# A change to a kernel

A Trainium2 kernel in raw Bass. Each change is traced through the code before it is run; then its result is given, and at the end why.

## The inputs

From the reference program:

~~~python
D_MODEL = 1024
BATCH = 1
SEQ = 1024
DEPTH = 2
CHUNK = 64
CONV_WIDTH = 512
CONV_GROUPS = 8
CONV_K = 3
RWKV_WIDTH = 512
RWKV_HEAD = 64
RWKV_HEADS = RWKV_WIDTH // RWKV_HEAD
D_DECAY_LORA = 64
D_AAA_LORA = 64
D_GATE_LORA = 128
A_COLS = 3 * CONV_WIDTH
RWKV_COLS = 3 * RWKV_WIDTH + D_DECAY_LORA + D_AAA_LORA + D_GATE_LORA
EVEN_IN_COLS = A_COLS + RWKV_COLS
EVEN_MIX_WIDTH = CONV_WIDTH + RWKV_WIDTH
N_HEADS = 16
N_KV_HEADS = 2
GROUP = N_HEADS // N_KV_HEADS
HEAD_DIM = 64
WINDOW = 128
WINDOW_CHUNKS = WINDOW // CHUNK
BAND = WINDOW_CHUNKS * CHUNK
QKV_COLS = (N_HEADS + 2 * N_KV_HEADS) * HEAD_DIM
D_FF = 4 * D_MODEL
EPS = 1e-6
LNX_EPS = 64e-5
NEG_INF = -1e30
N_EVEN = (DEPTH + 1) // 2
N_ODD = DEPTH // 2
kernel_name = "hybrid_conv_rwkv7_swa_sink_encoder"
_drawn_inputs = setup_inputs
def setup_inputs(seed: int = 0) -> dict:
    key = jax.random.key(seed)
    ks = jax.random.split(key, 32)
    nrm = lambda k, shape, scale: jax.random.normal(k, shape, jnp.float32) * scale
    d = D_MODEL
    return {
        "x": nrm(ks[0], (BATCH, SEQ, d), 1.0),
        "norm_mix": 1.0 + nrm(ks[1], (DEPTH, d), 0.02),
        "norm_mlp": 1.0 + nrm(ks[2], (DEPTH, d), 0.02),
        "mlp_up": nrm(ks[3], (DEPTH, d, D_FF), d ** -0.5),
        "mlp_down": nrm(ks[4], (DEPTH, D_FF, d), D_FF ** -0.5),
        "w_in_ab": nrm(ks[5], (N_EVEN, d, EVEN_IN_COLS), d ** -0.5),
        "conv_w": nrm(ks[6], (N_EVEN, CONV_K, CONV_WIDTH), CONV_K ** -0.5),
        "shift_mu": jax.random.uniform(ks[7], (N_EVEN, RWKV_COLS), jnp.float32),
        "w0": jax.random.uniform(ks[8], (N_EVEN, RWKV_WIDTH), jnp.float32, -3.0, 1.0),
        "w_decay2": nrm(ks[9], (N_EVEN, D_DECAY_LORA, RWKV_WIDTH), 0.5 * D_DECAY_LORA ** -0.5),
        "a0": nrm(ks[10], (N_EVEN, RWKV_WIDTH), 0.1),
        "w_aaa2": nrm(ks[11], (N_EVEN, D_AAA_LORA, RWKV_WIDTH), 0.5 * D_AAA_LORA ** -0.5),
        "w_gate2": nrm(ks[12], (N_EVEN, D_GATE_LORA, RWKV_WIDTH), D_GATE_LORA ** -0.5),
        "k_k": 0.85 + nrm(ks[13], (N_EVEN, RWKV_WIDTH), 0.05),
        "k_a": 1.0 + nrm(ks[14], (N_EVEN, RWKV_WIDTH), 0.05),
        "r_k": nrm(ks[15], (N_EVEN, RWKV_HEADS, RWKV_HEAD), 0.1),
        "lnx_w": 1.0 + nrm(ks[16], (N_EVEN, RWKV_WIDTH), 0.02),
        "lnx_b": nrm(ks[17], (N_EVEN, RWKV_WIDTH), 0.02),
        "w_out_ab": nrm(ks[18], (N_EVEN, EVEN_MIX_WIDTH, d), EVEN_MIX_WIDTH ** -0.5),
        "w_qkv": nrm(ks[19], (N_ODD, d, QKV_COLS), d ** -0.5),
        "q_gain": 1.0 + nrm(ks[20], (N_ODD, HEAD_DIM), 0.02),
        "k_gain": 1.0 + nrm(ks[21], (N_ODD, HEAD_DIM), 0.02),
        "sinks": nrm(ks[22], (N_ODD, N_HEADS), 0.5),
        "w_o": nrm(ks[23], (N_ODD, N_HEADS * HEAD_DIM, d), (N_HEADS * HEAD_DIM) ** -0.5),
    }
def setup_inputs(seed=0):
    import zlib
    import numpy as np
    out = dict(_drawn_inputs(seed))
    spreads = {}
    factors = {'w_decay2': 3.162,
     'a0': 3.376,
     'k_k': 8.0,
     'k_a': 3.184,
     'lnx_w': 8.0,
     'lnx_b': 8.0,
     'q_gain': 8.0,
     'k_gain': 8.0,
     'sinks': 4.662}
    for name, (base, spread) in spreads.items():
        noise = np.random.default_rng([zlib.crc32(name.encode()), seed]).standard_normal(out[name].shape)
        drawn = base * np.exp(spread * noise) if base else spread * noise
        out[name] = __import__('jax').numpy.asarray(drawn.astype(out[name].dtype))
    for name, factor in factors.items():
        out[name] = (out[name] * factor).astype(out[name].dtype)
    return out
~~~

## The kernel

This version passes the check below. Parts that the changes do not touch are left out, as marked.

~~~python
from contextlib import ExitStack
import numpy as np
import concourse.bass as bass
from concourse import mybir
from concourse.alu_op_type import AluOpType as ALU
ACT = mybir.ActivationFunctionType
AXX = mybir.AxisListType.X
F32 = mybir.dt.float32
F32R = mybir.dt.float32r
P = 128
D = 1024
S = 1024
KD = D // P
HALF = 512
NT = S // P
RH = 64
# ... lines 17 to 23 left out
WIN = 192
# ... lines 25 to 29 left out
V_MIX, V_MLP, V_MU, V_W0, V_A0, V_KK, V_KA, V_RK, V_LW, V_LB, V_CW, V_QG, V_KG = (
    0, 16, 32, 46, 50, 54, 58, 62, 66, 70, 74, 86, 87)
V_ROWS = 88
# ... lines 33 to 36 left out
N_EARLY = 15
N_LATE = 5
H_FILL = {"in": 0, "out": 1, "mlp0": 2, "qkv": 3, "wo": 4, "mlp1": 5}
def shape_constants():
# ... lines 41 to 61 left out
    first = seen & (key >= RH)
    c[:, C_DIST + WIN:C_END] = np.where(first, dist, np.float32(1e34))
    return c
def hybrid_trunk(nc, x, norm_mix, norm_mlp, mlp_up, mlp_down, w_in_ab, conv_w, shift_mu, w0,
# ... lines 66 to 69 left out
    def at(name, shape, kb, dt=F32):
        return nc.alloc_sbuf_tensor_at(name, [P] + shape, dt, offset=base + int(kb * 1024))
    X = at("residual", [KD, S], 0)
    Hh = at("h_hi", [KD, S], 32, F32R)
    Hl = at("h_lo", [KD, S], 64, F32R)
    WR = at("w_raw", [2, 1024], 96)
    WH = at("w_hi", [2, 1024], 104, F32R)
    WL = at("w_lo", [2, 1024], 112, F32R)
# ... lines 78 to 80 left out
    B2R, M3R, M4R = at("b2_raw", [2, 2, HALF], 144), at("t3_raw", [2, HALF], 190.5), at("t4_raw", [2, HALF], 198.5)
    B2H = at("b2_hi", [2, 2, HALF], 136, F32R)
    B2L = at("b2_lo", [2, 2, HALF], 144, F32R)
    B11H, B11L = at("b11_hi", [2, HALF], 152, F32R), at("b11_lo", [2, HALF], 156, F32R)
    M1H, M1L = at("t1_hi", [2, HALF], 160, F32R), at("t1_lo", [2, HALF], 164, F32R)
    M2H, M2L = at("t2_hi", [2, HALF], 168, F32R), at("t2_lo", [2, HALF], 172, F32R)
    M3H, M3L = at("t3_hi", [2, HALF], 176, F32R), at("t3_lo", [2, HALF], 190.5, F32R)
    M4H, M4L = at("t4_hi", [2, HALF], 194.5, F32R), at("t4_lo", [2, HALF], 198.5, F32R)
# ... lines 89 to 91 left out
    ST0 = at("stage0", [S + 4], 176)
    ST1 = at("stage1", [S + 4], 180.25)
    ST2 = at("stage2", [S + 4], 184.5)
    CON = at("constants", [C_END], 189)
    LOR = at("lora_w", [3, 4 * P], 197)
    VT = at("vectors", [96], 203)
    SNK = at("sink_cols", [NQ], 203.375)
    NSNK = at("minus_sinks", [NQ], 203.4375)
    T6 = at("prep_t6", [4, P], 203.5)
    GS = at("decay_ends", [2, 2, 4], 205.5)
    GSR = at("decay_ends_raw", [2, 4], 205.625)
    T7 = at("prep_t7", [4, P], 205.75)
    NR = at("key_norms", [2 * NP_], 188.84375)
    VR = at("group_norms", [2 * NP_], 188.875)
# ... lines 106 to 113 stand in the diff
    YLC = at("diag_y", [8, 32], 46)
    MTC = at("diag_mt", [8, 32], 47)
    TOK = at("token_major", [3, 4 * P], 48)
    MTRB = at("mt_rb", [8, 2, P], 56)
    ARBK = at("a_r_b_k_dec", [2, 4, 4, P], 64)
    XLC = at("diag_x", [MASKED, 8, 32], 176)
# ... lines 120 to 129 left out
    Q = at("q_then_o", [KD, S], 120)
# ... lines 131 to 134 left out
    QST = at("q_tile", [2, KD, P], 32)
# ... lines 136 to 140 left out
    STA = at("softmax_stats", [2, 6, NQ], 90)
    with ExitStack() as ctx:
        PS = ctx.enter_context(nc.psum_tensor("ps", [P, 8, HALF], F32))
        def sem(name):
            return ctx.enter_context(nc.semaphore(name))
        w_load = [sem("w_load0"), sem("w_load1")]
        w_hi, w_lo = sem("w_hi_done"), sem("w_lo_done")
        acc_done = sem("acc_done")
# ... lines 149 to 155 stand in the diff
        x_tr, x_ev, x_gain = sem("x_transposed"), sem("x_evacuated"), sem("x_gained")
        block = ctx.enter_context(nc.Block())
        seq = {"act": sem("act_waited"), "pool": sem("pool_waited"), "dve": sem("dve_waited"), "pe": sem("pe_waited")}
        def waited(engine, name):
            engine.sem_inc(seq[name], 1)
        ident = CON[:, C_ID:C_ID + P]
        blk = CON[:, C_BLK:C_BLK + P]
        ones = CON[:, C_ONE:C_ONE + P]
        def vb(row, n=4, m=P):
            return VT[:, row:row + n].unsqueeze(2).to_broadcast([P, n, m])
        def over(ap, n):
            return ap.unsqueeze(1).to_broadcast([P, n, ap.shape[1]])
        def acc(a_slot, half=None):
            return (PS[:, 2 * a_slot:2 * a_slot + 2, :] if half is None
                    else PS[:, 2 * a_slot + half, :])
        def acc2(a_slot):
            return acc(a_slot).rearrange("p b n -> p (b n)")
# ... lines 173 to 178 left out
        def load_unit(sp, slot, u, src, k=8):
            sp.wait_ge(w_lo, u + 1)
            sp.dma_start(WR[:, slot].rearrange("p (k n) -> p k n", k=k), src).then_inc(w_load[slot], 16)
        def split_hi(act, slot, n, need):
            act.wait_ge(w_load[slot], 16 * n + 16)
            act.wait_ge(acc_done, need)
            nc.scalar.copy(WH[:, slot], WR[:, slot]).then_inc(w_hi, 1)
        def split_lo(dve, slot, u):
            dve.wait_ge(w_hi, u + 1)
            nc.vector.tensor_tensor(WL[:, slot], WR[:, slot], WH[:, slot].bitcast(F32),
                                    ALU.subtract).then_inc(w_lo, 1)
# ... lines 190 to 194 left out
        w_sum, s_hi, s_lo = sem("weight_sums"), sem("weight_sums_hi"), sem("weight_sums_lo")
# ... lines 196 to 205 left out
        def product(t, slot, a_slot, a_half, u, nk, step, off, xh, xl, ready=None, new_unit=True, between=None):
            if new_unit:
                t.wait_ge(w_lo, u + 3)
            t.wait_ge(acc_free[a_slot], a_half + 1)
            for k in range(nk):
                if between and k in between:
                    between[k]()
                if ready is not None:
                    t.wait_ge(ready[0], ready[1] + k + 1)
                w_h = WH[:, slot, k * step + off:k * step + off + P]
                w_l = WL[:, slot, k * step + off:k * step + off + P]
                for ww, xx in ((w_h, xh), (w_h, xl), (w_l, xh)):
                    first, last = k == 0 and ww is w_h and xx is xh, k == nk - 1 and ww is w_l
                    for half in range(2):
                        m = nc.tensor.matmul(acc(a_slot, half), ww,
                                             xx[:, k, half * HALF:(half + 1) * HALF],
                                             start=first, stop=last)
            m.then_inc(acc_done, 1)
        def dense_pe(t, name, units):
            u0, a0_ = STAGE[name]
            fill = H_FILL[name]
            with t.Fori(0, units // 2) as i:
                for j in range(2):
                    product(t, j, j, a0_ // 2 + i, u0 + 2 * i + j, 8, P, 0, Hh, Hl,
                            ready=(h_lo, 8 * fill) if j == 0 else None)
        class Track:
            def __init__(self, name, steps, start=0):
                self.sem, self.steps, self.next, self.start = sem(name), steps, 0, start
            def done(self, instruction, step):
                assert self.steps[self.next] == step, (self.steps[self.next], step)
                self.next = (self.next + 1) % len(self.steps)
                instruction.then_inc(self.sem, 1)
            def wait(self, engine, chunk, step):
                engine.wait_ge(self.sem, len(self.steps) * chunk + (self.start + self.steps.index(step) + 1))
# ... lines 240 to 251 left out
        half_done, half_staged = sem("last_up_half_done"), sem("last_up_half_staged")
        out_tr, out_st, out_dma = sem("out_transposed"), sem("out_staged"), [sem("out_dma0"), sem("out_dma1")]
        def out_part(t, j, ks):
            u0, a0_ = STAGE["out"]
            if ks[0] == 0:
                t.wait_ge(w_lo, u0 + j + 3)
                t.wait_ge(acc_free[j], a0_ // 2 + 1)
            for k in ks:
                t.wait_ge(h_lo, 8 * H_FILL["out"] + k + 1)
                w_h, w_l = WH[:, j, k * P:k * P + P], WL[:, j, k * P:k * P + P]
                for ww, xx in ((w_h, Hh), (w_h, Hl), (w_l, Hh)):
                    first, last = k == 0 and ww is w_h and xx is Hh, k == 7 and ww is w_l
                    for half in range(2):
                        m = nc.tensor.matmul(acc(j, half), ww, xx[:, k, half * HALF:(half + 1) * HALF],
                                             start=first, stop=last, skip_group_check=True)
            if ks[-1] == 7:
                m.then_inc(acc_done, 1)
        def out_pe_rest(t):
# ... lines 270 to 272 left out
            with t.Fori(1, 4) as i:
                for j in range(2):
                    product(t, j, j, a0_ // 2 + i, u0 + 2 * i + j, 8, P, 0, Hh, Hl)
        def out_transposes(t, k):
            chunk_done(t, "end", k)
            t.wait_ge(out_st, k + 1)
            for tile in range(NT):
                m = nc.tensor.transpose(bank(2 * (k % 2) + tile // 4)[:, tile % 4],
                                        X[:, k, tile * P:tile * P + P], ident)
            m.then_inc(out_tr, 1)
        acc_banks67 = PS[:, 6:8, :].rearrange("p b n -> p (b n)")
        def by_block(ap):
            return ap.rearrange("p (k m c) -> p k m c", k=4, m=2)
        def mlp_pe(t, l):
            u0, a0_ = STAGE[f"mlp{l}"]
            def up(g, j, between=None):
                product(t, j % 2, j % 2, a0_ // 2 + 2 * g + j // 2, u0 + 8 * g + j, 8, P, 0, Hh, Hl,
                        ready=(h_lo, 8 * H_FILL[f"mlp{l}"]) if j == 0 else None, between=between)
            def up_by_halves(g, j):
                slot = j - 2
                t.wait_ge(w_lo, u0 + 8 * g + j + 3)
                t.wait_ge(acc_free[slot], a0_ // 2 + 2 * g + 1 + 1)
                for half in (1, 0):
                    for k in range(8):
                        w_h, w_l = WH[:, slot, k * P:k * P + P], WL[:, slot, k * P:k * P + P]
                        for ww, xx in ((w_h, Hh), (w_h, Hl), (w_l, Hh)):
                            first, last = k == 0 and ww is w_h and xx is Hh, k == 7 and ww is w_l
                            m = nc.tensor.matmul(acc(slot, half), ww, xx[:, k, half * HALF:(half + 1) * HALF],
                                                 start=first, stop=last)
                    m.then_inc(half_done if half else acc_done, 1)
            def block_product(bank_n, wh, wl, bh, bl, new):
                for c in range(2):
                    for ww, xx in ((wh, bh), (wh, bl), (wl, bh)):
                        m = nc.tensor.matmul(PS[:, bank_n, :], ww[:, c], xx[:, c],
                                             start=new and c == 0 and ww is wh and xx is bh,
                                             stop=c == 1 and ww is wl, skip_group_check=True)
                return m
            def down(g, p, after):
                G, slot, x_bank, y_bank, z_bank = 8 * l + g, p % 2, 4 + p % 2, 6, 7
                ah, al = by_block(WH[:, slot]), by_block(WL[:, slot])
                sh, sl = WSH[:, slot], WSL[:, slot]
                def p4(q):
                    dn_dve.wait(t, G, f"p7_{q}")
                    op_lo.wait(t, G, "t4_1")
                    qh, ql = by_block(WH[:, q % 2]), by_block(WL[:, q % 2])
# ... lines 318 to 331 left out
                t.wait_ge(w_lo, u0 + 8 * g + 4 + p + 3)
# ... lines 333 to 360 left out
            def group(g, between, after=None):
                for j in range(2):
                    up(g, j, between if j == 0 else None)
# ... lines 364 to 367 left out
            group(0, norm_between(t, f"mlp{l}"))
            with t.Fori(1, NG - l) as g:
                group(g, None)
            if l == 1:
                group(NG - 1, None, out_transposes)
                out_transposes(t, KD - 2)
                out_transposes(t, KD - 1)
        sq_pool, sq_last, ss_add = sem("squares_pool"), sem("last_square"), sem("squares_added")
        ss_tok, rms_done, rinv_done = sem("sum_squares_tokens"), sem("rms_done"), sem("rms_inverted")
        rinv_tr, ri_done = sem("rms_inverse_transposed"), sem("rms_inverse_ready")
        x_sq = sem("x_squared")
        NORMS = {"in": 0, "mlp0": 1, "qkv": 2, "mlp1": 3}
        def chunk_done(engine, name, k):
            if name in ("qkv", "end"):
                last = f"p4_{k // 2}" if k % 2 else "p3_3" if k == 6 else f"p2_{k // 2}"
                dn_dve.wait(engine, NG - 1 if name == "qkv" else 2 * NG - 1, last)
            else:
                engine.wait_ge(acc_free[k % 2], (STAGE[name][1] - 8 + k) // 2 + 2)
        def residual_done(engine, name):
            chunk_done(engine, name, KD - 1)
        def norm_pool(pool, name):
            base = 13 * (NORMS[name] - 1)
            TT = nc.gpsimd.tensor_tensor
            for k in range(KD - 1):
# ... lines 392 to 394 left out
                TT((ST1 if k else ST2)[:, 0:S], X[:, k], X[:, k], ALU.mult).then_inc(sq_pool, 1)
# ... lines 396 to 398 left out
        def norm_act(act, name, row):
            n, f = NORMS[name], H_FILL[name]
            act.wait_ge(acc_done, STAGE[name][1] + 2)
            for k in range(KD):
                chunk_done(act, name, k)
                nc.scalar.activation(Hh[:, k], X[:, k], ACT.Copy, scale=VT[:, row + k:row + k + 1]).then_inc(h_hi, 1)
                if k == 0:
                    chunk_done(act, name, KD - 1)
                    nc.scalar.activation(ST0[:, 0:S], X[:, KD - 1], ACT.Square).then_inc(sq_last, 1)
                if k == 3:
                    act.wait_ge(ss_tok, n)
                    rms_root(act, PS[:, 4, 0:NT])
            rms_spread(act, n)
        def rms_root(act, sums):
            nc.scalar.activation(RIV[:, 0:NT], sums, ACT.Sqrt, bias=VT[:, 90:91], scale=1.0 / D).then_inc(rms_done, 1)
        def rms_spread(act, n):
            act.wait_ge(rinv_tr, n + 1)
            nc.scalar.copy(RI[:, :], PS[:, 4:6, :].rearrange("p b n -> p (b n)")).then_inc(ri_done, 1)
# ... lines 417 to 419 left out
        def norm_dve(dve, name, row):
            n, f = NORMS[name], H_FILL[name]
            for k in range(KD):
                dve.wait_ge(h_hi, 8 * f + k + 1)
                nc.vector.scalar_tensor_tensor(Hl[:, k], X[:, k], VT[:, row + k:row + k + 1],
                                               Hh[:, k].bitcast(F32), ALU.mult, ALU.subtract).then_inc(h_lo, 1)
                if k == 0:
                    dve.wait_ge(sq_last, n)
                    dve.wait_ge(sq_pool, 13 * n)
                    nc.vector.tensor_tensor(ST2[:, 0:S], ST2[:, 0:S], ST0[:, 0:S], ALU.add).then_inc(ss_add, 1)
# ... lines 430 to 432 left out
        def norm_between(t, name):
            n = NORMS[name]
            def sums():
                t.wait_ge(ss_add, n)
                for tile in range(NT):
                    m = nc.tensor.matmul(PS[:, 4, tile:tile + 1], ST2[:, tile * P:tile * P + P], ones[:, 0:1],
                                         start=True, stop=True)
                m.then_inc(ss_tok, 1)
            def spread():
                t.wait_ge(rinv_done, n + 1)
                for tile in range(NT):
                    m = nc.tensor.transpose(bank(4 + tile // 4)[:, tile % 4],
                                            RIV[:, tile:tile + 1].to_broadcast([P, P]), ident)
                m.then_inc(rinv_tr, 1)
            return {5: spread} if name == "in" else {2: sums, 5: spread}
        def bank(n):
            return PS[:, n, :].rearrange("p (a m) -> p a m", m=P)
        def scale_out(dve, dst, slot):
            nc.vector.tensor_tensor(dst, acc2(slot), RI[:, :], ALU.mult).then_inc(acc_free[slot], 1)
        def h_lo_split(dve, f, k, src, pos=None):
            pos = k if pos is None else pos
            dve.wait_ge(h_hi, 8 * f + pos + 1)
            nc.vector.tensor_tensor(Hl[:, k], src, Hh[:, k].bitcast(F32), ALU.subtract).then_inc(h_lo, 1)
        R = (ST1[:, 0:S], ST2[:, 0:S])
        T0H, T1H = slice(0, HALF), slice(HALF, S)
        def mlp_act(act, l, g, last=False):
# ... lines 459 to 462 left out
            def square(tile, step):
                squares.done(nc.scalar.activation(tile, tile, ACT.Square), step)
# ... lines 465 to 467 left out
            act.wait_ge(dn_pe.sem, 28 * G + 1)
            split_hi(act, 1, n, ag + 2)
            for j in range(2):
                split_hi(act, j, n + 1, ag + 3 + j)
# ... lines 472 to 477 left out
            for c in range(2):
# ... lines 479 to 491 left out
                if c == 0:
                    split_hi(act, 0, n + 2, ag + 5)
                    sums_hi(1)
            split_hi(act, 1, n + 2, ag + 6)
            for d in (2, 3):
                sums_hi(d)
                dn_pe.wait(act, G, f"p4_{d - 2}")
                split_hi(act, d % 2, n + 3, ag + 6)
                if last and d == 2:
                    out_copy(act, 0)
                    out_copy(act, 1)
            if not last:
                dn_pe.wait(act, G, "p4_2")
                split_hi(act, 0, n + 4, ag + 6)
# ... lines 506 to 510 left out
        def mlp_pool(pool, l, g):
# ... lines 512 to 514 left out
            for d in range(4):
# ... lines 516 to 518 left out
                if d < 2:
                    pool.wait_ge(acc_done, a0_ + 4 * g + 3)
# ... lines 521 to 529 left out
        def mlp_dve(dve, l, g, last=False):
# ... lines 531 to 543 left out
            def add(step, chunk, half, bank_n, before=None):
# ... lines 545 to 547 left out
                xk = X[:, chunk, half * HALF:half * HALF + HALF]
                dn_dve.done(TT(xk, xk, PS[:, bank_n, :], ALU.add), step)
# ... lines 550 to 562 left out
            split_lo(dve, 1, u + 1)
            for j in range(2):
                dve.wait_ge(acc_done, ag + j + 3)
                relu(R[j], acc2(j), RI[:, :]).then_inc(acc_free[j], 1)
                split_lo(dve, j, u + 2 + j)
# ... lines 568 to 574 left out
            for c in range(2):
                dve.wait_ge(half_done, 2 * G + (c + 1))
                relu(b22[c], acc(c, 1), RI[:, T1H]).then_inc(half_staged, 1)
# ... lines 578 to 584 left out
                dve.wait_ge(acc_done, ag + 2 + c + 3)
                relu(b21[c], acc(c, 0), RI[:, T0H]).then_inc(acc_free[c], 1)
# ... lines 587 to 597 left out
                if c == 0:
                    split_lo(dve, 0, u + 4)
            sums_lo(1)
            split_lo(dve, 1, u + 5)
# ... lines 602 to 604 left out
            for p in (1, 2):
# ... lines 606 to 609 left out
                split_lo(dve, (p + 1) % 2, u + 5 + p)
# ... lines 611 to 616 left out
            if not last:
                split_lo(dve, 0, u + 8)
# ... lines 619 to 622 left out
        def out_residual_act(act):
            u0, a0_ = STAGE["out"]
            for n in range(1, 8):
                split_hi(act, (n + 1) % 2, (u0 + n + 1) // 2, a0_ + n + 2)
        def out_residual_dve(dve):
            u0, a0_ = STAGE["out"]
            for n in range(8):
                if n:
                    split_lo(dve, (n + 1) % 2, u0 + n + 1)
                dve.wait_ge(acc_done, a0_ + n + 3)
                nc.vector.tensor_tensor(X[:, n], X[:, n], acc2(n % 2), ALU.add)\
                    .then_inc(acc_free[n % 2], 1)
        def residual_act(act, name, units):
            u0, a0_ = STAGE[name]
            with act.Fori(0, units // 2) as i:
                for j in range(2):
                    split_hi(act, 1 - j, u0 // 2 + i + j, a0_ + 2 * i + j + 2)
        def residual_dve(dve, name, units):
            u0, a0_ = STAGE[name]
            with dve.Fori(0, units // 2) as i:
                for j in range(2):
                    split_lo(dve, 1 - j, u0 + 2 * i + j + 1)
                    dve.wait_ge(acc_done, a0_ + 2 * i + j + 3)
                    xk = X[:, bass.ds(2 * i + j, 1), :]
                    nc.vector.tensor_tensor(xk, xk, acc2(j).unsqueeze(1), ALU.add).then_inc(acc_free[j], 1)
        conv_step, conv_done, ya_out = sem("conv_step"), sem("conv_done"), sem("ya_out")
        gl_free = sem("conv_output_left")
        shift_diff, shift_done = sem("shift_diff"), sem("shift_done")
        lora_act = sem("lora_inputs_activated")
        def in_act(act):
            def splits(first, end):
# ... lines 654 to 660 stand in the diff
            splits(7, 12)
            split_hi(act, 1, 12, 26)
        def in_dve(dve):
            dve.wait_ge(h_lo, NT)
            nc.vector.memset(ST2[:, 0:2], 0.0).then_inc(conv_zero, 1)
            dve.wait_ge(conv_zero, 1)
            dve.wait_ge(ri_done, 1)
            with dve.Fori(0, 2) as i:
# ... lines 669 to 678 stand in the diff
                    dve.wait_ge(acc_free[q], 3 * i + q + 3)
                    cu = ST2
                    nc.vector.tensor_tensor(cu[:, 2:S + 2], ST1[:, 0:S], WA[:, :], ALU.mult).then_inc(conv_step, 1)
                    dve.wait_ge(conv_step, 4 * g + 1)
                    dve.wait_ge(gl_free, g + 1)
# ... lines 684 to 686 left out
                        nc.vector.scalar_tensor_tensor(GL[:, :], cu[:, n:S + n], w[n], GL[:, :], ALU.mult,
                                                       ALU.add).then_inc(conv_step, 1)
                    dve.wait_ge(conv_step, 4 * g + 4)
                    nc.vector.tensor_tensor(GL[:, :], GL[:, :], ST0[:, 0:S], ALU.mult).then_inc(conv_done, 1)
            dve.wait_ge(conv_done, 5)
# ... lines 692 to 698 stand in the diff
            shift(dve, 1, 13, 1, 6, GL[:, :].unsqueeze(1))
            def rkv_shift(i, j):
                shift(dve, 2 * i + (2 + j), 2 * i + j, j, i + 7, RKV[:, bass.ds(2 * i + j, 1), :])
            with dve.Fori(0, 5) as i:
                for j in range(2):
                    split_lo(dve, 1 - j, 2 * i + (15 + j))
                    rkv_shift(i, j)
            split_lo(dve, 1, 25)
            for j in range(2):
                rkv_shift(5, j)
        def shift(dve, n, m, slot, half, dst):
            st = (ST0, ST1)[slot]
            dve.wait_ge(acc_done, 2 * half + (slot + 3))
            dve.wait_ge(shift_done, n + 1)
            scale_out(dve, st[:, 1:S + 1], slot)
            dve.wait_ge(acc_free[slot], half + 2)
# ... lines 715 to 717 left out
            mu = VT[:, bass.ds(V_MU + m, 1)]
# ... lines 719 to 732 left out
        inv_act = Track("inverse_act", ["tok1", "tok3", "half", "y4", "full", "tok2", "z", "y5"])
# ... lines 734 to 743 left out
        state_zero, blocks_zero = sem("state_zero"), sem("inverse_blocks_zero")
# ... lines 745 to 749 left out
        def part(c, first):
            return RKV[:, first:first + 4, c * P:c * P + P]
# ... lines 752 to 755 left out
        def block_bank(n, w):
            return PS[:, n, :].rearrange("p (h m) -> p h m", m=w)
# ... lines 758 to 765 left out
        def body_pe(t, n):
# ... lines 767 to 788 left out
            def row_products(q, b):
                for j in two:
                    for par in two:
                        rows = half_rows(par)
                        m = MM(PS[:, B_M[par], 2 * P * j:2 * P * j + 2 * P].rearrange("p (a m) -> p a m", m=P),
# ... lines 794 to 796 left out
            def to_tokens(name):
                for p in range(4):
                    src = {"tok1": ARBK[:, s, B_, p], "tok2": ARBK[:, s, K_, p],
                           "tok3": RKV[:, 8 + p, n * P:n * P + P]}[name]
                    m = TR(bank(TOK_SLOT[name][1])[:, p], src, ident)
# ... lines 802 to 815 left out
            if state:
                inv_act.wait(t, c, "z")
                inv_dve.wait(t, c, "tt5")
                for h in range(8):
                    m = MM(PS[:, B_M[1], RH * h:RH * h + RH], TIT[:, h], ZZ[:, RH * h:RH * h + RH],
# ... lines 821 to 833 left out
            if state:
                if c:
                    out_dve.wait(t, c - 1, "yb")
                for h in range(8):
                    lo = RH * (h % 2)
                    MM(PS[lo:lo + RH, B_OUT, P * (h // 2):P * (h // 2) + P], TOK[:, 2, RH * h:RH * h + RH],
# ... lines 840 to 844 left out
                if c < NT - 1:
                    for left, right in ((TOK[:, 1], TOK[:, 2]), (TOK[:, 0], UU)):
                        for h in range(8):
                            m = MM(PS[half_rows(h % 2), B_M[0], RH * (h // 2):RH * (h // 2) + RH],
                                   left[:, RH * h:RH * h + RH], right[:, RH * h:RH * h + RH],
                                   start=right is not UU and h < 2, stop=right is UU,
                                   skip_group_check=True)
                    sums_pe.done(m, "s")
                for h in range(8):
                    lo = RH * (h % 2)
                    m = MM(PS[lo:lo + RH, B_OUT, P * (h // 2):P * (h // 2) + P], UU[:, RH * h:RH * h + RH],
# ... lines 856 to 863 left out
            if prep:
                prep_act.wait(t, e, "sq")
                prep_dve.wait(t, e, "zws")
                for p in range(NP_):
                    m = MM(PS[:, B_PREP, 2 * p:2 * p + 2], T6[:, p], blk[:, 0:P:RH], start=True, stop=True)
# ... lines 869 to 883 left out
            if state:
                out_act.wait(t, c, "sq")
                out_dve.wait(t, c, "d")
                for p in range(NP_):
                    m = MM(PS[:, B_OUT, 2 * p:2 * p + 2], SQO[:, p], blk[:, 0:P:RH], start=True, stop=True)
# ... lines 889 to 896 left out
            if prep:
                prep_act.wait(t, e, "spread")
                for p in range(NP_):
                    m = TR(bank(B_PREP)[:, p], T6[:, p], ident)
# ... lines 901 to 908 left out
            if state:
                out_act.wait(t, c, "spread")
                for p in range(NP_):
                    m = TR(bank(B_OUT)[:, p], SQO[:, p], ident)
# ... lines 913 to 947 left out
            if inv:
                inv_act.wait(t, n, "tok3")
                for h in range(8):
                    m = MM(PS[:, B_Z, RH * h:RH * h + RH], NTRK[:, h, 0], TOK[:, 2, RH * h:RH * h + RH],
# ... lines 952 to 955 left out
                inv_act.wait(t, n, "half")
# ... lines 957 to 973 left out
        def body_act(act, n):
# ... lines 975 to 980 left out
            def tokens(name):
                slot, bank_n = TOK_SLOT[name]
                inv_pe.wait(act, n, name)
                inv_act.done(nc.scalar.copy(TOK[:, slot], PS[:, bank_n]), name)
            if prep:
                prep_dve.wait(act, e, "kkr")
                prep_act.done(A(T6[:, :], T5[:, :], ACT.Square), "sq")
# ... lines 988 to 996 left out
            if prep:
# ... lines 998 to 1000 left out
                prep_act.done(A(NR[:, :], PS[:, B_PREP, 0:2 * NP_], ACT.Sqrt), "nrm")
            if state:
                out_dve.wait(act, c, "d")
                out_act.done(A(SQO[:, :], part(c, 4), ACT.Square), "sq")
# ... lines 1005 to 1218 left out
        def body_pool(pool, n):
# ... lines 1220 to 1229 left out
            if prep:
# ... lines 1231 to 1233 left out
                prep_pool.done(TT(T7[:, :], T7[:, :], vb(V_RK), ALU.mult), "rk2")
            if state:
                out_dve.wait(pool, c, "m1")
                out_pool.done(TT(part(c, 4), part(c, 4), vb(V_LW), ALU.mult), "m2")
        ya_back = sem("ya_back")
        def mixed_source(k):
            return RKV[:, k + 8] if k < 4 else RKV[:, k - 4]
        def mixed_act(act, k):
# ... lines 1242 to 1245 left out
            nc.scalar.copy(Hh[:, k], mixed_source(k)).then_inc(h_hi, 1)
            if k == 0:
                split_hi(act, 0, 13, 28)
        def mixed_dve(dve, k):
            h_lo_split(dve, 1, k, mixed_source(k))
            if k == 0:
                split_lo(dve, 0, 26)
        qk_sq, qk_ms, qk_sd, qk_rc, qk_ex, qk_tr, qk_norm = (
            sem("qk_squared"), sem("qk_mean_square"), sem("qk_root"), sem("qk_inverted"), sem("qk_expanded"),
            sem("qk_inverse_transposed"), sem("qk_normed"))
        k2_in, v_tr, v_tok = sem("k2_in"), sem("v_transposed"), sem("v_token_major")
        SQB = (SQ[:, 0:S], ST2[:, 0:S])
        STB = (ST0[:, 0:S], ST1[:, 0:S])
        def qkv_pe(t):
            u0, a0_ = STAGE["qkv"]
            def unit(j, slot, half, between, ready=None):
                product(t, slot, slot, a0_ // 2 + half, u0 + j, 8, P, 0, Hh, Hl, ready=ready, between=between)
            def mean_square(n, slot):
                t.wait_ge(qk_sq, n + 1)
                for tile in range(NT):
                    m = nc.tensor.matmul(PS[:, 4, 2 * tile:2 * tile + 2], SQB[slot][:, tile * P:tile * P + P],
                                         blk[:, 0:P:RH], start=True, stop=True)
                m.then_inc(qk_ms, 1)
            def spread(n, slot):
                t.wait_ge(qk_ex, n + 1)
                t.wait_ge(qk_norm, n + 2)
                for tile in range(NT):
                    m = nc.tensor.transpose(bank(6 + tile // 4)[:, tile % 4],
                                            SQB[slot][:, tile * P:tile * P + P], ident)
# ... lines 1275 to 1277 left out
            def v_transposes():
# ... lines 1279 to 1281 left out
                for n in range(9):
                    m = nc.tensor.transpose(bank((6, 7, 5)[n // 4])[:, n % 4], VP[:, P * n:P * n + P], ident)
                m.then_inc(v_tr, 1)
            unit(0, 0, 0, norm_between(t, "qkv"), ready=(h_lo, 8 * H_FILL["qkv"]))
# ... lines 1286 to 1294 left out
        def qkv_act(act):
            u0, a0_ = STAGE["qkv"]
            def inverse_root(n, slot):
                act.wait_ge(qk_norm, 3 if at_start(n, 2) and n == 1 else n + 1)
                nc.scalar.activation(SQB[slot], STB[slot], ACT.Square).then_inc(qk_sq, 1)
                act.wait_ge(qk_ms, n + 1)
                nc.scalar.activation(QR[:, :], PS[:, 4, 0:2 * NT], ACT.Sqrt, bias=VT[:, 90:91], scale=1.0 / RH)\
# ... lines 1302 to 1305 left out
            def step(j, slot, i, n):
                split_hi(act, slot, u0 // 2 + i + 1, a0_ + j + 3)
                if n is not None:
                    act.wait_ge(acc_free[slot], a0_ // 2 + i + 2)
                    inverse_root(n, slot)
            split_hi(act, 1, u0 // 2, a0_ + 2)
# ... lines 1312 to 1319 left out
        def qkv_dve(dve):
            u0, a0_ = STAGE["qkv"]
            def stage(j, slot, n, dst):
                dve.wait_ge(acc_done, a0_ + j + 3)
                if n is not None:
# ... lines 1325 to 1330 left out
            def norm(n, slot, dst):
                invert(n)
                nc.vector.scalar_tensor_tensor(dst, STB[slot], VT[:, V_QS:V_QS + 1], acc_banks67, ALU.mult,
# ... lines 1334 to 1336 left out
            split_lo(dve, 1, u0 + 1)
            stage(0, 0, 0, STB[0])
            split_lo(dve, 0, u0 + 2)
            invert(0)
            dve.wait_ge(pads_zero, 3)
            for kv in two:
                rows = slice(RH * kv, RH * kv + RH)
                m = nc.vector.scalar_tensor_tensor(K2[rows, kv, kv, RH:RH + S], STB[0][rows], VT[rows, V_KG:V_KG + 1],
# ... lines 1345 to 1347 left out
            split_lo(dve, 1, u0 + 3)
# ... lines 1349 to 1353 left out
            split_lo(dve, 0, u0 + 4)
            norm(1, 0, Q[:, 0])
            with dve.Fori(0, 3) as i:
                stage(2 * i + 3, 1, 2 * i + 2, STB[1])
                split_lo(dve, 1, u0 + 2 * i + 5)
                norm(2 * i + 2, 1, q(2 * i + 1))
                stage(2 * i + 4, 0, 2 * i + 3, STB[0])
                split_lo(dve, 0, u0 + 2 * i + 6)
# ... lines 1362 to 1373 left out
        ptb_zero, nsnk_ok = sem("probs_rest_zero"), sem("minus_sinks_ready")
        slopes = [2.0 ** (-8.0 * (h + 1) / NQ) for h in range(NQ)]
        def score_banks(g):
            return PS[:, 2 * (g % 2):2 * (g % 2) + 2, 0:2 * WIN]
# ... lines 1378 to 1398 left out
        def probs_transposes(t, tile, s, g):
# ... lines 1400 to 1406 left out
            for j in range(4):
                m = nc.tensor.transpose(bank(4)[:, j], PP[:, s, 4 * g + j, 0:P], ident)
            pv_pe.done(m, f"ta{g}")
            for j in range(4):
                m = nc.tensor.transpose(bank(5)[0:RH, j], PP[:, s, 4 * g + j, P:WIN], ident)
            pv_pe.done(m, f"tb{g}")
        def value_products(t, tile, s):
# ... lines 1414 to 1420 left out
            for kv in range(NKV):
                for n, pt in enumerate((PTA, PTB)):
                    for par in two:
                        o = PS[RH * par:RH * par + RH, 6 + kv].rearrange("p (a m) -> p a m", m=P)
# ... lines 1425 to 1427 left out
        def round_pe(t, new, old, s):
            for g in range(4):
                if new is not None and g < 3:
                    score_products(t, new, s, g + 1)
                if g == 3 and new is not None and not (isinstance(new, int) and new == NT - 1):
                    score_products(t, new + 1, 1 - s, 0)
                if old is not None:
                    probs_transposes(t, old, 1 - s, g)
            if old is not None:
                value_products(t, old, 1 - s)
        def round_dve(dve, new, old, s):
            o = 1 - s
            first = C_DIST + WIN if at_start(new, 1) else C_DIST
            dist = CON[:, first:first + WIN]
            for g in range(4):
                hs = slice(4 * g, 4 * g + 4)
                if new is not None:
# ... lines 1445 to 1458 left out
                if old is not None:
# ... lines 1460 to 1471 left out
            if new is not None:
                sc_dve.wait(dve, new, "neg3")
                sc_dve.done(nc.vector.tensor_tensor(STA[:, s, 3], SNK[:, :], STA[:, s, 2], ALU.add), "sink")
            if old is not None:
# ... lines 1476 to 1481 left out
        def round_act(act, new, old, s):
            for g in range(4):
                if new is not None:
                    sc_dve.wait(act, new, f"neg{g}")
                    for h in range(4 * g, 4 * g + 4):
                        m = nc.scalar.activation(PP[:, s, h], PP[:, s, h], ACT.Exp, bias=STA[:, s, 2, h:h + 1],
                                                 accum_out=STA[:, s, 4, h:h + 1])
# ... lines 1489 to 1492 left out
                if old is not None:
                    pv_pe.wait(act, old, f"ta{g}")
                    pv_act.done(nc.scalar.copy(PTA[:, 4 * g:4 * g + 4], bank(4)), f"e{g}")
            if old is not None:
# ... lines 1497 to 1500 left out
        def round_pool(pool, new, old, s):
            o = 1 - s
            if new is not None and not (isinstance(new, int) and new == NT - 1):
                q_tile(pool, new + 1, o)
            if old is not None:
# ... lines 1506 to 1511 left out
            if new is not None:
# ... lines 1513 to 1522 left out
        def attn_split(eng, act):
            for k in range(KD):
                if act:
                    if k == 0:
                        pv_act.wait(eng, NT - 1, "o1")
                    nc.scalar.copy(Hh[:, k], Q[:, k]).then_inc(h_hi, 1)
                else:
                    h_lo_split(eng, 4, k, Q[:, k])
# ... lines 1531 to 1537 stand in the diff
                          (V_W0, w0.rearrange("l (k p) -> (l k) p", p=P)),
                          (V_A0, a0.rearrange("l (k p) -> (l k) p", p=P)),
                          (V_KK, k_k.rearrange("l (k p) -> (l k) p", p=P)),
                          (V_KA, k_a.rearrange("l (k p) -> (l k) p", p=P)),
                          (V_RK, r_k.rearrange("l (k h) n -> (l k) (h n)", h=2)),
                          (V_LW, lnx_w.rearrange("l (k p) -> (l k) p", p=P)),
# ... lines 1544 to 1546 left out
        def _(sp):
            sp.dma_start(CON[:, 0:C_MU], consts[:, 0:C_MU]).then_inc(ident_in, 16)
            for row, src in PARAMETER_ROWS[0:7]:
                sp.dma_start(VROW[row:row + src.shape[0], :], src).then_inc(const_in, 16)
# ... lines 1551 to 1581 left out
            with sp.Fori(0, KD // 2) as i:
# ... lines 1583 to 1586 left out
            for j in two:
                sp.wait_ge(out_dma[j], 16 * (KD // 2 + 1))
        @block.gpsimd
        def _(pool):
            pool.sem_inc(gl_free, 1)
            pool.sem_inc(w_sum, 16)
            nc.gpsimd.memset(VT[:, 90:91], EPS).then_inc(eps_set, 1)
            nc.gpsimd.memset(VT[:, 91:92], LNX_EPS).then_inc(eps_set, 1)
# ... lines 1595 to 1604 stand in the diff
                pool.wait_ge(ya_out, 16 * g + 16)
                pool.sem_inc(gl_free, 1)
            pool.wait_ge(lora_act, 2)
            pool.wait_ge(late_in, 16 * N_LATE)
            pool.wait_ge(shift_done, 2 + 14)
            nc.gpsimd.memset(SP_[:, :], 0.0).then_inc(state_zero, 1)
# ... lines 1611 to 1644 left out
        def x_high(act, tile):
            act.wait_ge(x_gain, tile + 1)
            nc.scalar.copy(Hh[:, :, tile * P:tile * P + P], GX[tile % 2]).then_inc(h_hi, 1)
        @block.scalar
        def _(act):
            for row, src in PARAMETER_ROWS[7:]:
                act.dma_start(VROW[row:row + src.shape[0], :], src).then_inc(const_in, 16)
            for half in two:
                act.dma_start(VROW[V_QG:V_QG + 1, RH * half:RH * half + RH], q_gain).then_inc(const_in, 16)
                act.dma_start(VROW[V_KG:V_KG + 1, RH * half:RH * half + RH], k_gain).then_inc(const_in, 16)
            for tile in range(NT):
# ... lines 1656 to 1671 stand in the diff
            rms_spread(act, 0)
            in_act(act)
            for n in range(-1, NT + 1):
                body_act(act, n)
            for k in range(4, KD):
# ... lines 1677 to 1681 left out
            norm_act(act, "qkv", V_MIX + KD)
# ... lines 1683 to 1686 left out
            norm_act(act, "mlp1", V_MLP + KD)
            with act.Fori(0, NG - 1) as g:
                mlp_act(act, 1, g)
            mlp_act(act, 1, NG - 1, last=True)
            for k in range(2, KD):
                out_copy(act, k)
        @block.tensor
        def _(t):
            t.sem_inc(acc_done, 2)
# ... lines 1696 to 1714 stand in the diff
            t.wait_ge(late_in, 16 * N_LATE)
            for n in range(-1, NT + 1):
                body_pe(t, n)
            out_pe_rest(t)
            mlp_pe(t, 0)
# ... lines 1720 to 1726 left out
        def _(dve):
            dve.sem_inc(w_lo, 2)
            for j in two:
                dve.sem_inc(acc_free[j], 1)
            dve.sem_inc(x_ev, 2)
            dve.sem_inc(out_st, 2)
            dve.sem_inc(conv_done, 1)
# ... lines 1734 to 1758 stand in the diff
            for n in range(-1, NT + 1):
                body_dve(dve, n)
            for k in range(4, KD):
                mixed_dve(dve, k)
            out_residual_dve(dve)
# ... lines 1764 to 1766 left out
            norm_dve(dve, "qkv", V_MIX + KD)
# ... lines 1768 to 1774 left out
            norm_dve(dve, "mlp1", V_MLP + KD)
            with dve.Fori(0, NG - 1) as g:
                mlp_dve(dve, 1, g)
            mlp_dve(dve, 1, NG - 1, last=True)
# ... lines 1779 to 1794 left out
~~~

## The check

Each version is built for the chip and then run in the instruction-level simulator with its race detector on. The run must end, and the outputs must be finite and agree with the reference within bounds. A version can fail by a data race, a semaphore race, a deadlock, NaN or inf, wrong values, a read of memory that it has not written, or a refusal by the build. The simulator fills memory that was never written with NaN and refuses most reads of bytes that still belong to an earlier tile.

## Change 1, to the kernel above

~~~diff
--- before.py
+++ after.py
@@ -106,8 +106,8 @@
     RI = at("rms_inverse", [S], 203.5)
     SSQ = at("sum_squares", [NT], 188.625)
     RIV = at("rms_inverse_tokens", [2 * NT], 188.6875)
-    XIN = at("x_in_tile", [4, KD, P], 120)
-    VROW = at("vector_rows", [P], 136)
+    XIN = at("x_in_tile", [NT, KD, P], 120)
+    VROW = at("vector_rows", [P], 152)
     T0, T1, T2, T3, T4, T5 = (at(f"prep_t{n}", [4, P], 32 + 2 * n) for n in range(6))
     TIC = at("diag_inv", [8, 32], 44)
     TTC = at("diag_inv_t", [8, 32], 45)
@@ -149,7 +149,7 @@
         acc_free = [sem("acc_free0"), sem("acc_free1")]
         h_hi, h_lo = sem("h_hi_done"), sem("h_lo_done")
         ident_in, const_in, late_in = sem("ident_in"), sem("const_in"), sem("late_const_in")
-        x_in = [sem(f"x_in{j}") for j in range(4)]
+        x_in = [sem(f"x_in{j}") for j in range(NT)]
         lora_zero, dist_in = sem("lora_pads_zero"), sem("distances_in")
         vec_t, vec_ok, eps_set = sem("vectors_transposed"), sem("vectors_ready"), sem("eps_set")
         pads_zero, conv_zero, shift_zero = sem("attn_pads_zero"), sem("conv_zero"), sem("shift_zero")
@@ -654,7 +654,8 @@
                 with act.Fori(first, end) as i:
                     for j in range(2):
                         split_hi(act, 1 - j, i + j, 2 * i + j + 2)
-            splits(0, 7)
+            split_hi(act, 0, 1, 3)
+            splits(1, 7)
             act.wait_ge(shift_done, 2 + 2)
             nc.scalar.activation(WA[0:RH, :], WA[0:RH, :], ACT.Tanh).then_inc(lora_act, 1)
             nc.scalar.activation(GL[:, :], GL[:, :], ACT.Sigmoid).then_inc(lora_act, 1)
@@ -669,10 +670,10 @@
                 for q in range(2):
                     for r in range(3):
                         j = 3 * q + r
-                        split_lo(dve, (j + 1) % 2, 6 * i + j + 1)
                         dve.wait_ge(acc_done, 6 * i + j + 3)
                         dve.wait_ge(conv_done, 2 * i + q + 1)
                         scale_out(dve, (ST0[:, 0:S], ST1[:, 0:S], WA[:, 0:S])[r], j % 2)
+                        split_lo(dve, j % 2, 6 * i + j + 2)
                     g = 2 * i + q
                     w = VT[:, bass.ds(V_CW + g, 1)], VT[:, bass.ds(V_CW + 4 + g, 1)], \
                         VT[:, bass.ds(V_CW + 8 + g, 1)]
@@ -692,7 +693,6 @@
             nc.vector.memset(ST0[:, 0:1], 0.0).then_inc(shift_zero, 1)
             nc.vector.memset(ST1[:, 0:1], 0.0).then_inc(shift_zero, 1)
             dve.wait_ge(shift_zero, 2)
-            split_lo(dve, 1, 13)
             dve.wait_ge(gl_free, 5)
             shift(dve, 0, 12, 0, 6, WA[:, :].unsqueeze(1))
             split_lo(dve, 0, 14)
@@ -1531,7 +1531,7 @@
         OT = at("out_chunk", [2, NT, P], 32)
         GX = [b[:, 0:S].rearrange("p (k n) -> p k n", k=KD) for b in (ST1, ST2)]
         def x_banks(tile):
-            return PS[:, 2 * (tile % 2):2 * (tile % 2) + 2, :].rearrange("p b (k n) -> p (b k) n", n=P)
+            return PS[:, 4 + 2 * (tile % 2):6 + 2 * (tile % 2), :].rearrange("p b (k n) -> p (b k) n", n=P)
         PARAMETER_ROWS = [(V_MIX, norm_mix.rearrange("l (k p) -> (l k) p", p=P)),
                           (V_MLP, norm_mlp.rearrange("l (k p) -> (l k) p", p=P)),
                           (V_MU, shift_mu.rearrange("l (k p) -> (l k) p", p=P)),
@@ -1595,10 +1595,7 @@
             nc.gpsimd.memset(LOR[:, 0:2], 0.0).then_inc(lora_zero, 1)
             xin = x[0].rearrange("(t p) (k n) -> t p k n", p=P, n=P)
             for tile in range(NT):
-                if tile >= 4:
-                    pool.wait_ge(x_tr, 2 + tile - 3)
-                    pool.wait_ge(x_sq, tile - 3)
-                pool.dma_start(XIN[:, tile % 4], xin[tile]).then_inc(x_in[tile % 4], 16)
+                pool.dma_start(XIN[:, tile], xin[tile]).then_inc(x_in[tile], 16)
             for g in range(4):
                 pool.wait_ge(conv_done, g + 2)
                 pool.dma_start(ya_dram[g], GL[:, :]).then_inc(ya_out, 16)
@@ -1656,16 +1653,14 @@
                 cols = slice(tile * P, tile * P + P)
                 act.wait_ge(x_tr, tile + 3)
                 nc.scalar.copy(X[:, :, cols], x_banks(tile)).then_inc(x_ev, 1)
-                if tile == NT - 1:
-                    x_high(act, tile)
+                x_high(act, tile)
+                if tile in (3, 5):
+                    split_hi(act, tile // 2 - 1, 0, 2)
+            for tile in range(NT):
                 if tile:
                     act.wait_ge(x_sq, tile)
-                nc.scalar.activation(ST0[:, 0:S], XIN[:, tile % 4], ACT.Square, accum_out=SSQ[:, tile:tile + 1])\
+                nc.scalar.activation(ST0[:, 0:S], XIN[:, tile], ACT.Square, accum_out=SSQ[:, tile:tile + 1])\
                     .then_inc(x_sq, 1)
-                if tile < NT - 1:
-                    x_high(act, tile)
-                if tile == NT - 3:
-                    split_hi(act, 0, 0, 1)
             act.wait_ge(eps_set, 2)
             act.wait_ge(x_sq, NT)
             rms_root(act, SSQ[:, :])
@@ -1696,19 +1691,39 @@
             t.sem_inc(dn_pe.sem, 1)
             t.sem_inc(x_tr, 2)
             t.wait_ge(ident_in, 16)
-            for tile in range(NT):
-                t.wait_ge(x_in[tile % 4], 16 * (tile // 4) + 16)
+            def x_transposes(tile):
+                t.wait_ge(x_in[tile], 16)
                 t.wait_ge(x_ev, tile + 1)
+                if tile >= 2:
+                    t.wait_ge(x_gain, tile - 1)
                 for k in range(KD):
-                    m = nc.tensor.transpose(x_banks(tile)[:, k], XIN[:, tile % 4, k], ident)
+                    m = nc.tensor.transpose(x_banks(tile)[:, k], XIN[:, tile, k], ident)
                 m.then_inc(x_tr, 1)
-                if tile == 0:
-                    t.wait_ge(const_in, 16 * N_EARLY)
-                    nc.tensor.transpose(PS[:, 7, 0:V_ROWS], VROW[0:V_ROWS, :], ident[0:V_ROWS, 0:V_ROWS])\
-                        .then_inc(vec_t, 1)
+            def first_units(j, half, between):
+                for k in range(KD):
+                    if k in between:
+                        between[k]()
+                    w_h, w_l = WH[:, j, k * P:k * P + P], WL[:, j, k * P:k * P + P]
+                    for ww, xx in ((w_h, Hh), (w_h, Hl), (w_l, Hh)):
+                        first, last = k == 0 and ww is w_h and xx is Hh, k == KD - 1 and ww is w_l
+                        m = nc.tensor.matmul(acc(j, half), ww, xx[:, k, half * HALF:(half + 1) * HALF],
+                                             start=first, stop=last)
+                if half:
+                    m.then_inc(acc_done, 1)
+            x_transposes(0)
+            t.wait_ge(const_in, 16 * N_EARLY)
+            nc.tensor.transpose(PS[:, 3, 0:V_ROWS], VROW[0:V_ROWS, :], ident[0:V_ROWS, 0:V_ROWS]).then_inc(vec_t, 1)
+            for tile in range(1, NT - 1):
+                x_transposes(tile)
+            t.wait_ge(w_lo, 3)
+            t.wait_ge(h_lo, 4)
+            first_units(0, 0, {1: lambda: x_transposes(NT - 1)})
+            t.wait_ge(w_lo, 4)
+            t.wait_ge(vec_ok, 1)
+            first_units(1, 0, {})
             t.wait_ge(h_lo, NT)
-            product(t, 0, 0, 0, 0, 8, P, 0, Hh, Hl, between=norm_between(t, "in"))
-            product(t, 1, 1, 0, 1, 8, P, 0, Hh, Hl)
+            first_units(0, 1, {})
+            first_units(1, 1, {1: norm_between(t, "in")[5]})
             with t.Fori(1, 13) as i:
                 for j in two:
                     product(t, j, j, i, 2 * i + j, 8, P, 0, Hh, Hl)
@@ -1734,25 +1749,24 @@
             dve.sem_inc(shift_done, 2)
             dve.sem_inc(qk_norm, 2)
             dve.wait_ge(vec_t, 1)
-            nc.vector.tensor_copy(VT[:, 0:V_ROWS], PS[:, 7, 0:V_ROWS]).then_inc(vec_ok, 1)
+            nc.vector.tensor_copy(VT[:, 0:V_ROWS], PS[:, 3, 0:V_ROWS]).then_inc(vec_ok, 1)
             dve.wait_ge(vec_ok, 1)
             nc.vector.tensor_scalar(VT[:, V_QS:V_QS + 1], VT[:, V_QG:V_QG + 1], float(RH) ** -0.5, None,
                                     ALU.mult).then_inc(vec_ok, 1)
             dve.wait_ge(vec_ok, 2)
             for tile in range(NT + 1):
                 if tile < NT:
-                    dve.wait_ge(x_ev, tile + 3)
+                    dve.wait_ge(x_tr, tile + 3)
                     if tile >= 2:
                         dve.wait_ge(h_lo, tile - 1)
-                    nc.vector.tensor_tensor(GX[tile % 2], X[:, :, tile * P:tile * P + P], vb(V_MIX, KD),
-                                            ALU.mult).then_inc(x_gain, 1)
-                if tile == NT - 1:
-                    split_lo(dve, 0, 0)
+                    nc.vector.tensor_tensor(GX[tile % 2], x_banks(tile), vb(V_MIX, KD), ALU.mult).then_inc(x_gain, 1)
                 if tile:
                     dve.wait_ge(h_hi, tile)
                     cols = slice((tile - 1) * P, tile * P)
                     nc.vector.tensor_tensor(Hl[:, :, cols], GX[(tile - 1) % 2], Hh[:, :, cols].bitcast(F32),
                                             ALU.subtract).then_inc(h_lo, 1)
+                if tile in (4, 7):
+                    split_lo(dve, tile // 7, tile // 7)
             rms_invert(dve, 0)
             in_dve(dve)
             dve.wait_ge(late_in, 16 * N_LATE)
~~~

### Trace

1. The hunks in order.
 - `XIN` grows from 4 to `NT` = 8 tiles (120–152 KiB), and `VROW` moves from 136 to 152.
 - `x_in` becomes 8 semaphores.
 - `in_act`: `splits(0, 7)` becomes `split_hi(act, 0, 1, 3)` plus `splits(1, 7)`.
 - `in_dve`: `split_lo` moves after `scale_out`, with slot `j % 2` and unit `6 * i + j + 2`. The separate `split_lo(dve, 1, 13)` goes.
 - `x_banks` moves from banks 0–3 to banks 4–7.
 - Pool: the `x_tr` and `x_sq` waits before reloading `XIN` go.
 - ACT: `x_high` follows each copy, two `split_hi` calls come at tiles 3 and 5, and the squares get a loop of their own.
 - PE: `x_transposes`, `first_units`, and the vector transpose in bank 3.
 - DVE: the vectors are read from bank 3, `GX` is computed from `x_banks` under `x_tr`, and `split_lo` comes at tiles 4 and 7.

2. Space. `XIN` is 8·8·128·4 B = 32 KiB per partition, 120 to 152, and `VROW` takes 152 to 152.5. `WL` ends at 120. Printed aliases such as `B2H` at 136 and `B11H` at 152 belong to the MLP stage. Does an early writer hit 136–152.5? The printed early writes go to `ST0`, `ST1`, `ST2`, `LOR` and `VT`, all above 176. The address of `RKV` is left out. Its printed shift writes come after `ri_done`, hence after every square. No collision is shown.

3. Input DMAs. Each tile has its own slot and semaphore: 16 arrives once, and PE waits `x_in[tile]` for 16. The removed waits guarded slot reuse, which no longer exists. The ACT squares read `XIN[:, tile]` after ACT has waited for that tile's `x_tr`, which follows PE's wait on the DMA. Ordered.

4. Bank reuse by PE. `x_ev` starts at 2. For tile 2, PE waits `x_ev >= 3` (copy of tile 0) and `x_gain >= 1` (DVE product of tile 0). For tile 7 it waits `x_ev >= 8` (tile 5 copied) and `x_gain >= 6` (tile 5 multiplied). Both readers of the banks are covered before the overwrite.

5. `GX` and `Hh`. At tile 2, DVE waits `h_lo >= 1` before rewriting `GX[0]`. That `h_lo` followed `h_hi >= 1`, so ACT's read of `GX[0]` is complete as well. At tile 7, `h_lo >= 6` does the same for tile 5. This reuse closes.

6. Can the prologue deadlock? ACT raises `w_hi` to 1 after `x_high(3)` and to 2 after `x_high(5)`. Its `acc_done` need of 2 is met by the initial increment. DVE at tile 4 waits `w_hi >= 1` and lifts `w_lo` from 2 to 3. PE's `first_units(0, 0)` waits `w_lo >= 3` and `h_lo >= 4`, both reached by the end of DVE's iteration 4. At k = 1 it issues tile 7's transposes, whose `x_ev` and `x_gain` needs come from tile 5. DVE's tile 7 then gets `x_tr >= 10`, and `split_lo(dve, 1, 1)` gives `w_lo` 4 for `first_units(1, 0)`. No cycle.

7. Accumulation. Unit 0 uses banks 0 and 1, unit 1 banks 2 and 3, one bank per half. Half 0 reads columns 0–511, tiles 0–3, covered by `h_lo >= 4`. Half 1 waits `h_lo >= 8`. The vector transpose in bank 3 is read by DVE before `vec_ok` 1, which PE awaits before unit 1. Tile 7's transposes go to banks 6 and 7, so their flags do not clear the open group in bank 0. `acc_done` rises only at half 1: unit 0 gives 3, unit 1 gives 4.

8. Weight splits. The old `w_hi` order was slot 0 pair 0, slot 1 pair 0, slot 0 pair 1, and so on. The new order is the same: `split_hi(act, 0, 1, 3)` is unit 2, then `splits(1, 7)` gives units 3 to 14. On DVE, i = 0, j = 0 waits `acc_done >= 3`, scales, and splits unit 2, giving `w_lo` 5, which `product` for u = 2 needs. At i = 0, j = 3 unit 5 goes to slot 1. At i = 1, j = 5 unit 13 goes to slot 1, replacing the removed call. Unit 14 follows. Each `WL` overwrite comes after the slot's previous unit completed.

9. RMS path. `spread` at k = 1 of `first_units(1, 1)` waits `rinv_done >= 1`. ACT reaches `rms_root` after eight squares, which need nothing from that product. DVE inverts after its loop. Banks 4 and 5 were last read for tile 6, before `rms_done` on ACT and before the inversion on DVE. `ri_done` then frees `in_dve`. Clean.

10. The new PSUM reader. Before, DVE waited `x_ev, tile + 3` and read `X` in SBUF. Now `dve.wait_ge(x_tr, tile + 3)` precedes a `tensor_tensor` reading `x_banks(tile)`, while ACT's `act.wait_ge(x_tr, tile + 3)` precedes `nc.scalar.copy(X[:, :, cols], x_banks(tile))`. The operand itself is legal: one PSUM input, with `VT` and `GX` in SBUF. Is anything ordering the two readers? For tile 0 both wake at `x_tr` = 3 and read banks 4 and 5 on all 128 partitions; DVE may be held briefly by the `vec_ok` work.

11. For tile 3, both wait for `x_tr` 6 and read banks 6 and 7. DVE's other wait, `h_lo >= 2`, concerns tile 1, and ACT's copy waits on nothing from DVE's tile 3. For tile 7 both wait for 10. `x_high` waits `x_gain`, but only after the copy, and DVE's `h_hi` wait comes after its own read. Nothing separates the pair on any trip. The Trainium skill's PSUM page states that ScalarE and VectorE reading the same bank and quadrant at once is a collision, reads against reads included, and that it returns wrong data.

12. Weighing. Semaphore counts, slot reuse, accumulation and splits all close. The one fault is the unordered ACT and DVE read pair on banks 4–7, created by replacing `x_ev` with `x_tr`. It recurs in all eight tiles and comes early. Neither reader writes PSUM, so a detector that compares only writes would let it through, and the values would then be right. By the stated bank rule, the forecast is a PSUM bank conflict, held with moderate confidence.

Verdict before the run: it fails with a data race (chance of passing: 46 in 100).

### Result

The version failed with a data race.

~~~text
PsumBankConflict: PSUM bank conflict (core 0): DVE READ(ps) and the earlier Activation READ(ps) both use PSUM bank 4, partitions 0-31, and nothing orders them: the earlier instruction is Activation instruction #9 and engine DVE is only synchronized with Activation instructions through #0.
Prior Instruction I-1042 : ACT TensorCopy wait:S[x_transposed]>=3 out=[dt.float32@residual_49_set:[[8192, 128], [1024, 8], [1, 128]]] in=[dt.float32@ps_set+2048:[[4096, 128], [1, 1024]]]  update:S[x_evacuated]++1
Current Instruction I-10764 : DVE TensorTensor wait:S[x_transposed]>=3 out=[dt.float32@stage1_77_set:[[1028, 128], [1, 1024]]] in=[dt.float32@ps_set+2048:[[4096, 128], [1, 1024]], dt.float32@vectors_81_set:[[96, 128], [1, 8], [0, 128]]] op=AluOpType.mult  update:S[x_gained]++1
~~~

## Trying a fix

Steps 10 and 11 found this. The message is tile 0: the ACT TensorCopy and the DVE TensorTensor both wait `x_transposed` >= 3 and read `ps` from bank 4. The repair must order DVE after that copy; `x_ev` at `tile + 3` does, in every trip.

~~~diff
--- before.py
+++ after.py
@@ -1757,5 +1757,5 @@
             for tile in range(NT + 1):
                 if tile < NT:
-                    dve.wait_ge(x_tr, tile + 3)
+                    dve.wait_ge(x_ev, tile + 3)
                     if tile >= 2:
                         dve.wait_ge(h_lo, tile - 1)
~~~

`x_ev` starts at 2, so `tile + 3` counts this tile's copy, and that copy followed `x_tr`. ACT's next copy in the same banks follows PE's `x_gain` wait, so both directions are ordered. No cycle appears: the copy precedes `x_high`, which alone waits for DVE. The product still reads `x_banks`. The remaining risk is a fault in the left-out lines, such as an early writer over the larger `XIN`; counts for splits and accumulation close. Chance of passing: 88 in 100.

The patched version passed the check.

The run confirms that the `x_ev` wait closes the read pair and that no further fault is reported; the patched version was not run on a chip. The patch cures the fault: DVE still reads `x_banks` and gives up only starting together with ACT's copy. The opposite order, ACT waiting for `x_gain` at `tile + 1` before its copy, would also separate the two reads, so the "must" in the text before the patch is too strong.

## Why change 1 failed

The rule that decides the case comes from the Trainium skill's PSUM page: two engines on one bank and quadrant at once collide, reads included. Before the change, DVE read `X` in SBUF behind `dve.wait_ge(x_ev, tile + 3)`, so ACT alone read the banks of `x_banks`. The page reports error 1004 and mostly wrong data, so on a chip the results would be harmed where the reads overlap (not run).

The trace in hindsight. Steps 10 and 11 decided it, and they hold. Step 12's doubt, that a detector comparing only writes would let the pair through, is settled: this checker reports two reads. Step 2's list of printed early writes is incomplete: `X`, `Hh`, `Hl` and the weight buffers are written early too, and they end at or below 120 KiB, so no collision follows. The counts in steps 4 to 8, such as `x_ev` starting at 2 and `w_lo` reaching 5 after unit 2, recompute from the printed lines. The first run stopped before it could test them all; the patched version keeps those counts and passed.

To carry over. When a change moves an engine's read from an SBUF copy to the PSUM banks that another engine is copying out, check that a wait orders the two readers, since on trn2 two reads of one bank and quadrant already conflict.
